# A change to a kernel

A Trainium2 kernel in raw Bass. Each change is traced through the code before it is run; then its result is given, and at the end why.

## The inputs

From the reference program:

~~~python
D_MODEL = 1024
BATCH = 1
SEQ = 512
DEPTH = 1
DEC_BATCH = 8
DEC_SEQ = 8
PAST_LEN = 4096
PAGE_SIZE = 128
D_MIX = D_MODEL
D_ATTN = D_MIX // 2
D_SSM = D_MIX - D_ATTN
HEAD_DIM = 64
N_HEADS = D_ATTN // HEAD_DIM
N_KV_HEADS = N_HEADS
ATTN_SCALE = HEAD_DIM ** -0.5
Q_BLOCK = 128
FORGET_BIAS_INIT = 3.0
SSM_GROUP = 16
N_SSM_GROUPS = D_SSM // SSM_GROUP
SSM_STATE = 64
DT_MIN = 1e-3
DT_MAX = 1e-1
N_EXPERTS = 64
TOP_K = 8
D_EXPERT = 256
D_SHARED = 256
ROUTE_SCALE = 2.5
ROUTER_BIAS_SCALE = 0.01
MOE_BLOCK = 128
RMS_EPS = 1e-6
IN_SPLITS = (D_ATTN, 2 * D_ATTN, 3 * D_ATTN, 3 * D_ATTN + N_HEADS)
D_IN = 3 * D_ATTN + N_HEADS + D_SSM
kernel_name = 'hymba_fox_s5_moe_step'
~~~

The reference program's inputs, by name, type and shape:

~~~text
x_prompt: float32 [1, 512, 1024]
x_sample: float32 [8, 8, 1024]
cache_k: float32 [1, 320, 128, 8, 64]
cache_v: float32 [1, 320, 128, 8, 64]
cache_logf: float32 [1, 320, 128, 8]
page_table: int32 [8, 32]
state_ssm_re: float32 [1, 8, 32, 64]
state_ssm_im: float32 [1, 8, 32, 64]
norm_mix_w: float32 [1, 1024]
w_in: float32 [1, 1024, 2056]
b_forget: float32 [1, 8]
q_norm_w: float32 [1, 64]
k_norm_w: float32 [1, 64]
lambda_re: float32 [1, 32, 64]
lambda_im: float32 [1, 32, 64]
log_dt: float32 [1, 32]
b_re: float32 [1, 32, 64, 16]
b_im: float32 [1, 32, 64, 16]
c_re: float32 [1, 32, 16, 64]
c_im: float32 [1, 32, 16, 64]
d_skip: float32 [1, 512]
w_glu: float32 [1, 512, 512]
b_glu: float32 [1, 512]
attn_out_norm_w: float32 [1, 512]
ssm_out_norm_w: float32 [1, 512]
w_out: float32 [1, 1024, 1024]
norm_ffn_w: float32 [1, 1024]
w_router: float32 [1, 1024, 64]
router_bias: float32 [1, 64]
w_gate_e: float32 [1, 64, 1024, 256]
w_up_e: float32 [1, 64, 1024, 256]
w_down_e: float32 [1, 64, 256, 1024]
w_gate_s: float32 [1, 1024, 256]
w_up_s: float32 [1, 1024, 256]
w_down_s: float32 [1, 256, 1024]
~~~

## The kernel

This version passes the check below. Parts that the changes do not touch are left out, as marked.

~~~python
import concourse.bass as bass
from concourse import mybir
from contextlib import ExitStack
import numpy as np
F32 = mybir.dt.float32
I32 = mybir.dt.int32
ALU = mybir.AluOpType
ACT = mybir.ActivationFunctionType
AX = mybir.AxisListType
P = 128
D = 1024
SEQ = 512
DEC_B, DEC_S = 8, 8
T_S = DEC_B * DEC_S
# ... lines 15 to 18 left out
DA = 512
HD = 64
NH = 8
HP = NH // 2
# ... lines 23 to 25 left out
GC = 16
NG = DS // GC
NS = 64
PAGE = 128
NPG = 32
# ... lines 31 to 37 left out
L = 8
NC_P = SEQ // L
NCH = T // L
# ... lines 41 to 51 left out
    sb = nc.alloc_sbuf_tensor
    m.ident = sb("ident", [P, P], F32)
# ... lines 54 to 82 left out
def project(nc, a, o, m):
    sb, sem = nc.alloc_sbuf_tensor, m.sem
# ... lines 85 to 89 left out
    m.uT = sb("uT", [P, KS, T], F32)
# ... lines 91 to 99 left out
    with (
        nc.sbuf_tensor("vec_rows", [32, P], F32) as vec_rows,
        nc.sbuf_tensor("w_in", [P, KD, D_IN], F32) as w_in,
        nc.sbuf_tensor("xn", [P, 2, D], F32) as xn,
        nc.sbuf_tensor("xT", [P, KD, T], F32) as xT,
        nc.sbuf_tensor("qkn", [P, 2, 2, DA], F32) as qkn,
        nc.sbuf_tensor("sq", [P, 2, 2 * DA], F32) as sq,
        nc.sbuf_tensor("stat", [P, 3, TT], F32) as stat,
        nc.sbuf_tensor("hstat", [P, 2, 3, 16], F32) as hstat,
        nc.sbuf_tensor("fl", [P, 3, TT * NH], F32) as fl,
        nc.psum_tensor("tr", [P, 2, 512], F32) as tr,
        nc.psum_tensor("pq", [P, 2, 512], F32) as pq,
        nc.psum_tensor("pv", [P, 512], F32) as pv,
        nc.psum_tensor("pf", [P, 512], F32) as pf,
        nc.psum_tensor("pu", [P, 2, 512], F32) as pu,
    ):
# ... lines 116 to 126 left out
        with nc.Block(no_gpsimd_drain=True) as block:
# ... lines 128 to 151 left out
            def _(act):
                for name, at, n in (("norm_mix_w", NORM_MIX, 8), ("norm_ffn_w", NORM_FFN, 8), ("attn_out_norm_w", ATTN_OUT, 4),
                                    ("ssm_out_norm_w", SSM_OUT, 4), ("b_glu", B_GLU, 4), ("d_skip", D_SKIP, 4)):
                    act.dma_start(vec_rows[at:at + n, :], a[name][0].rearrange("(k p) -> k p", p=P)).then_inc(vec_loaded, 16)
# ... lines 156 to 158 left out
                for t in range(TT):
# ... lines 160 to 163 left out
                    act.activation(sq[0:n, 0, :], m.xres[0:n, t, :], ACT.Square,
                                   accum_out=stat[0:n, 0, t:t + 1]).then_inc(sumsq_done, 1)
# ... lines 166 to 169 left out
                act.copy(m.columns[:, :], pv[:, 0:32]).then_inc(col_done, 1)
# ... lines 171 to 175 left out
                for t in range(TT):
# ... lines 177 to 182 left out
                    act.copy(m.v[0:n, t, :], pv[0:n, :]).then_inc(v_done, 1)
# ... lines 184 to 193 left out
                act.activation(fl[0:T_S, 2, PT * NH:], fl[0:T_S, 1, PT * NH:], ACT.Ln, bias=1.0).then_inc(fln_done, 1)
                for i in range(2 * KS):
                    c, part = i // 2, i % 2
                    act.wait_ge(u_mm, i + 1)
                    if part == 0:
                        act.copy(m.uT[:, c, 0:SEQ], pu[:, 0, :]).then_inc(u_done, 1)
                    else:
                        act.copy(m.uT[:, c, SEQ:T], pu[:, 1, 0:T_S]).then_inc(u_done, 1)
            @block.vector
            def _(dve):
# ... lines 204 to 210 left out
                for t in range(TT):
# ... lines 212 to 217 left out
                    for half in range(2):
                        dve.wait_ge(xn_tr, 2 * t + half + 1)
                        w = m.columns[:, NORM_MIX + 4 * half:NORM_MIX + 4 * half + 4].unsqueeze(2).to_broadcast((P, 4, n))
                        dve.tensor_tensor(xT[:, 4 * half:4 * half + 4, cols(t)],
                                          tr[:, half, :].rearrange("p (k n) -> p k n", n=P)[:, :, 0:n], w, ALU.mult).then_inc(xT_done, 1)
# ... lines 223 to 256 left out
            def _(pe):
                pe.wait_ge(vec_loaded, 16 * 11)
                pe.transpose(pv[:, 0:32], vec_rows[:, :], m.ident[0:32, 0:32]).then_inc(col_tr, 1)
                for t in range(TT):
                    n = rows(t)
                    pe.wait_ge(xn_done, t + 1)
                    for half in range(2):
                        if t >= 1:
                            pe.wait_ge(xT_done, 2 * (t - 1) + half + 1)
# ... lines 266 to 311 left out
def prompt_attention(nc, a, o, m):
    sb, sem = nc.alloc_sbuf_tensor, m.sem
    m.mixT = sb("mixT", [P, KA + KS, T], F32)
    UNITS = 2 * PT
    with (
        nc.sbuf_tensor("c_tok", [P, PT, NH], F32) as c_tok,
        nc.sbuf_tensor("neg_c", [NH, SEQ], F32) as neg_c,
        nc.sbuf_tensor("neg_c_of", [NH, NH, SEQ], F32) as neg_c_of,
        nc.sbuf_tensor("q_pair", [P, SEQ], F32) as q_pair,
        nc.sbuf_tensor("k_pair", [P, SEQ], F32) as k_pair,
        nc.sbuf_tensor("probs", [P, 2, SEQ], F32) as probs,
        nc.sbuf_tensor("probsT", [P, 2, SEQ], F32) as probsT,
        nc.sbuf_tensor("o_pair", [P, PT, P], F32) as o_pair,
        nc.sbuf_tensor("row_stat", [P, 2, 4], F32) as row_stat,
        nc.psum_tensor("ps_s", [P, 2, 512], F32) as ps_s,
        nc.psum_tensor("ps_t", [P, 2, 512], F32) as ps_t,
        nc.psum_tensor("ps_o", [P, 2, 512], F32) as ps_o,
        nc.psum_tensor("ps_c", [P, 512], F32) as ps_c,
    ):
# ... lines 331 to 334 left out
        with nc.Block(no_gpsimd_drain=True) as block:
            @block.tensor
            def _(pe):
                pe.sem_inc(s_mm, 1)
# ... lines 339 to 348 left out
                def scores(i, u):
# ... lines 350 to 379 left out
            def _(pool):
                with pool.Fori(0, HP) as i:
# ... lines 382 to 385 left out
                    pool.sem_inc(pair_staged, 1)
            @block.scalar
            def _(act):
                act.sem_inc(probs_done, 2)
                act.sem_inc(o_done, 2)
                act.wait_ge(cT_mm, 1)
                act.activation(neg_c[:, :], ps_o[0:NH, 0, :], ACT.Copy, scale=-1.0).then_inc(c_ready, 1)
                with act.Fori(0, HP) as i:
                    def output(u):
                        h, t = divmod(u, PT)
                        act.wait_ge(inv_done, i * UNITS + u + 1)
                        act.wait_ge(o_mm, i * UNITS + u + 1)
                        if u == 0:
                            act.wait_ge(oT_done, i + 1)
                        act.activation(o_pair[:, t, h * HD:(h + 1) * HD], ps_o[:, u % 2, 0:HD], ACT.Copy,
                                       scale=row_stat[:, u % 2, 3:4]).then_inc(o_done, 1)
                    for u in range(UNITS):
# ... lines 403 to 405 left out
                        act.activation(probs[:, u % 2, 0:n], ps_s[:, u % 2, 0:n], ACT.Exp, bias=row_stat[:, u % 2, 1:2],
                                       accum_out=row_stat[:, u % 2, 2:3]).then_inc(probs_done, 1)
# ... lines 408 to 411 left out
            def _(dve):
                dve.sem_inc(probsT_done, 2)
                dve.sem_inc(oT_done, 1)
                dve.sem_inc(t_mm, 2)
# ... lines 416 to 421 left out
                with dve.Fori(0, HP) as i:
# ... lines 423 to 426 left out
                    for u in range(UNITS):
# ... lines 428 to 440 left out
                        dve.reciprocal(stat[:, 3:4], stat[:, 2:3]).then_inc(inv_done, 1)
                    transposed(UNITS - 1)
                    dve.wait_ge(oT_mm, i + 1)
                    dve.tensor_copy(m.mixT[:, bass.ds(i, 1), 0:SEQ].rearrange("p a n -> p (a n)"), ps_c[:, :]).then_inc(oT_done, 1)
GB = 4
N_GB = NG // GB
def state_space(nc, a, o, m):
    sem = m.sem
# ... lines 449 to 454 left out
    with ExitStack() as scope:
        sb = lambda *args: scope.enter_context(nc.sbuf_tensor(*args))
        ps = lambda *args: scope.enter_context(nc.psum_tensor(*args))
# ... lines 458 to 493 left out
        lam_tr, lam_sb, exp_done, red_done, sin_done = sem("lam_tr"), sem("lam_sb"), sem("dt_exp"), sem("red_done"), sem("sin_done")
# ... lines 495 to 501 left out
        with nc.Block(no_gpsimd_drain=True) as block:
# ... lines 503 to 528 left out
            def _(act):
                act.sem_inc(e_sb, 1)
# ... lines 531 to 542 left out
                for k in range(KS):
                    act.copy(u_perm[:, k, :, :], m.uT[:, k, :].rearrange("p (n s) -> p s n", s=L)).then_inc(perm_done, 1)
                act.activation(w[:, 0, :], m.log_dt, ACT.Exp).then_inc(exp_done, 1)
# ... lines 546 to 549 left out
                with act.Fori(0, N_GB) as i:
# ... lines 551 to 554 left out
                    act.copy(w_12[:, :, 2, :], blk[:, :, 0:NS]).then_inc(w_sb, 1)
# ... lines 556 to 562 left out
                act.copy(t_all[:, L - 1, :, :].rearrange("p g c -> p (g c)"), ps_k[:, :]).then_inc(k7_sb, 1)
                for i, t in enumerate(range(L - 1)):
                    act.wait_ge(shift_mm, i + 1)
                    act.copy(t_all[:, t, :, :].rearrange("p g c -> p (g c)"), ps_x[:, i % 2, :]).then_inc(shift_sb, 1)
                act.drain()
                with act.Fori(0, N_GB // 2) as i:
                    for b in range(2):
                        act.wait_ge(y_mm, 2 * i + b + 1)
                        act.copy(t_blk[:, b, :, :].rearrange("p g (t c) -> p g t c", t=L),
                                 t_all[:, :, bass.ds((2 * i + b) * GB, GB), :].rearrange("p t g c -> p g t c")).then_inc(t_staged, 1)
                act.wait_ge(fin_tr, 1)
                act.copy(st_out[0:NG, 0, :], ps_x[0:NG, 1, 0:P])
                act.copy(st_out[:, 1:3, :], ps_x[:, 1, P:3 * P].rearrange("p (a x) -> p a x", a=2)).then_inc(fin_sb, 1)
# ... lines 576 to 579 left out
                for c in range(KS):
                    act.wait_ge(glu_mm, c + 1)
                    bias = m.columns[:, m.col["b_glu"] + c:m.col["b_glu"] + c + 1]
                    act.activation(m.mixT[:, KA + c, 0:SEQ], (ps_e, ps_x)[c % 2][:, 0, :], ACT.Sigmoid, bias=bias)
                    act.activation(m.mixT[:, KA + c, SEQ:T], (ps_e, ps_x)[c % 2][:, 1, 0:T_S], ACT.Sigmoid, bias=bias).then_inc(gate_done, 1)
            @block.gpsimd
            def _(pool):
# ... lines 587 to 595 left out
                pool.sem_inc(consts_c, 1)
            @block.vector
            def _(dve):
                dve.sem_inc(y_sb, 1)
# ... lines 600 to 605 left out
                dve.wait_ge(exp_done, 1)
# ... lines 607 to 636 left out
                dve.reciprocal(W(8), W(8))
# ... lines 638 to 685 left out
                dve.tensor_copy(h_start[:, NC_P:NCH, :, :].rearrange("p b w g -> p w b g"),
                                ps_x[:, 0, :].rearrange("p (w b g) -> p w b g", w=2, b=DEC_B)).then_inc(rows_sb, 1)
                with dve.Fori(0, N_GB) as i:
                    dve.wait_ge(w_tr, i + 1)
                    dve.wait_ge(e_mm, i + 1)
                    gs = bass.ds(i * GB, GB)
# ... lines 692 to 711 left out
                with dve.Fori(0, NC_P - 1) as n:
                    at = lambda tile, k: tile[:, bass.ds(n + k, 1), :, :].rearrange("p n w g -> p (n w) g")
                    step(at(h_start, 0), at(e_end, 0), at(h_start, 1))
                step(h_start[:, NC_P - 1], e_end[:, NC_P - 1], h_last[:, :, :])
                full = lambda x: x.unsqueeze(1).to_broadcast((P, DEC_B, NG))
# ... lines 717 to 723 left out
                with dve.Fori(0, N_GB) as i:
                    gs = bass.ds(i * GB, GB)
# ... lines 726 to 738 left out
                for k in range(KS):
                    dve.scalar_tensor_tensor(z_in[:, k, :, :].rearrange("p s n -> p (s n)").rearrange("p (n s) -> p s n", s=L),
                                             m.uT[:, k, :].rearrange("p (n s) -> p s n", s=L),
# ... lines 742 to 747 left out
            def _(pe):
                for done in (w_tr, e_mm, y_mm):
                    pe.sem_inc(done, 1)
                pe.wait_ge(loaded, 16 * 8)
                for i in range(2):
                    last = pe.transpose(ps_w[:, i * NG:(i + 1) * NG], lam_rows[:, i, :], m.ident[0:NG, 0:NG])
                last.then_inc(lam_tr, 1)
                pe.wait_ge(c_loaded, 16 * 8)
                for i in range(2):
                    for t in range(4):
                        last = pe.transpose(ps_x[:, i, t * P:(t + 1) * P], c_rows[:, t, i, :], m.ident[:, :])
                    last.then_inc(rows_tr, 1)
                pe.wait_ge(rows_sb, 1)
                for i in range(2):
                    for t in range(2):
                        last = pe.transpose(ps_x[:, 0, (2 * i + t) * P:(2 * i + t + 1) * P], st_rows[:, t, i, :], m.ident[:, :])
# ... lines 764 to 767 left out
                with pe.Fori(0, N_GB) as i:
                    pe.wait_ge(x_done, i + 1)
                    for g in range(GB):
                        pe.transpose(ps_w[:, g * P:(g + 1) * P], x_pow[:, 0, g, :], m.ident[:, :])
                    for g in range(GB):
                        last = pe.matmul(ps_k[:, bass.ds(i * GB * GC + g * GC, GC)], x_pow[:, 0, g, :],
                                         c_12[:, 0, bass.ds(i * GB + g, 1), :].rearrange("p a c -> p (a c)"), start=True, stop=True, skip_group_check=True)
# ... lines 775 to 777 left out
                    for g in range(GB):
                        for k in range(2):
                            at = (2 * (g % 2) + k) * NCH
                            last = pe.matmul(ps_e[:, g // 2, at:at + NCH], w_12[:, g, k:k + 2, :].rearrange("p a x -> p (a x)"),
                                             u_chunk[:, bass.ds(i * GB + g, 1), :].rearrange("p a n -> p (a n)"), start=True, stop=True)
# ... lines 783 to 785 left out
                for i, t in enumerate(range(L - 1)):
                    if i >= 2:
                        pe.wait_ge(shift_sb, i - 1)
                    at = GC * (L - 1 - t)
                    pe.matmul(ps_x[:, i % 2, :], shift_id[:, at:at + P], t_all[:, L - 1, :, :].rearrange("p g c -> p (g c)"),
# ... lines 791 to 793 left out
                pe.transpose(ps_x[0:NG, 1, 0:P], h_last[:, 0, :], m.ident[:, :])
                for i in range(2):
                    last = pe.transpose(ps_x[:, 1, (1 + i) * P:(2 + i) * P],
                                        h_last_s[:, 4 * i:4 * i + 4, :].rearrange("p b g -> p (b g)"), m.ident[:, :])
                last.then_inc(fin_tr, 1)
                with pe.Fori(0, N_GB // 2) as i:
                    for b in range(2):
# ... lines 801 to 804 left out
                        for g in range(GB):
                            out = ps_w[:, g * NCH:(g + 1) * NCH]
                            grp = bass.ds(n * GB + g, 1)
# ... lines 808 to 822 left out
RING = 8
N_RUN = NPG // RING
GRP = 4
N_GRP = NPG // GRP
PAST = NPG * PAGE
ROWS = P
def sample_attention(nc, a, o, m):
    sem = m.sem
    table = a["page_table"]
    logf_pages = a["cache_logf"][0].rearrange("n k h -> n (k h)")
    bias_scr = nc.dram_tensor("bias_scr", (DEC_B, NH, NPG, PAGE), F32, kind="Internal").ap()
    with ExitStack() as scope:
        sb = lambda *args: scope.enter_context(nc.sbuf_tensor(*args))
        ps = lambda *args: scope.enter_context(nc.psum_tensor(*args))
        k_ring = sb("k_ring", [P, RING, DA], F32)
        v_ring = sb("v_ring", [P, RING, DA], F32)
        page_row = sb("page_row", [1, DEC_B * NPG], I32)
        page_col = sb("page_col", [P, 2, 1], I32)
        seq_after = sb("seq_after", [P, P], F32)
        after = sb("after", [P, 2, NH], F32)
        bias = sb("bias", [ROWS, PAST], F32)
        head_of = sb("head_of", [NH, HP, 4, DEC_S], F32)
        query_of = sb("query_of", [DEC_S, HP, 4, DEC_S], F32)
        mask_q = sb("mask_q", [DEC_S, DEC_B, T_S], F32)
        neg_cn = sb("neg_cn", [T_S, NH], F32)
        neg_cnT = sb("neg_cnT", [NH, T_S], F32)
        bias_new = sb("bias_new", [ROWS, DEC_B, T_S], F32)
# ... lines 850 to 868 stand in the diff
        v_in = [sem(f"v_in{i}") for i in range(RING)]
        masks_done, tot_done, after_mm, suffix_done, bias_written, bias_in, bias_used = (
# ... lines 871 to 877 stand in the diff
        with nc.Block(no_gpsimd_drain=True) as block:
            @block.sync
            def _(sp):
                sp.dma_start(page_row[:, :], table.rearrange("b p -> (b p)").unsqueeze(0)).then_inc(table_in, 16)
                with nc.allow_non_contiguous_dma(reason="256 indices"):
                    sp.dma_start(page_col[:, :, :], table.rearrange("(t b) p -> (b p) t", t=2).unsqueeze(2)).then_inc(table_in, 16)
                sp.wait_ge(table_in, 32)
                def pages(cache, ring, arrived, used, b):
                    with sp.Fori(0, N_RUN) as r:
                        for i in range(RING):
                            n = b * NPG + r * RING + i
                            if i % 8 == 0:
                                _, ids = nc.values_load_multi_w_load_instructions(
                                    page_row[0:1, bass.ds(n, 8)], engines=(mybir.EngineType.SP,), min_val=0, max_val=N_POOL - 1)
                            sp.wait_ge(used, n + 1)
                            sp.dma_start(ring[:, i, :], cache[0, bass.ds(ids[i % 8], 1)].rearrange("n k h d -> (n k) (h d)")).then_inc(arrived[i], 16)
                def row_bias(b):
                    sp.wait_ge(bias_used, b)
                    for j in range(HP):
                        src = bias_scr[bass.ds(b, 1), 2 * j:2 * j + 2].rearrange("b h g k -> (b h) (g k)")
                        sp.dma_start(bias[32 * j:32 * j + 2 * DEC_S, :],
                                     src.unsqueeze(1).to_broadcast((2, DEC_S, PAST))).then_inc(bias_in, 16)
                sp.wait_ge(suffix_done, 1)
                for b in range(DEC_B):
                    t, at = b // 4, (b % 4) * NPG
                    sp.dma_start(bias_scr[b].rearrange("h g k -> g h k"), suffix[at:at + NPG, t, :, :]).then_inc(bias_written, 16)
                sp.wait_ge(bias_written, 16 * DEC_B)
                row_bias(0)
                pages(a["cache_k"], k_ring, k_in, kT_mm, 0)
                with sp.Fori(0, DEC_B - 1) as b:
                    row_bias(b + 1)
                    pages(a["cache_k"], k_ring, k_in, kT_mm, b + 1)
                    pages(a["cache_v"], v_ring, v_in, v_used, b)
                pages(a["cache_v"], v_ring, v_in, v_used, DEC_B - 1)
            @block.gpsimd
            def _(pool):
                for tile, value in ((seq_after[:, :], 1.0), (q_rows[:, :, :, :, :], 0.0), (bias[:, :], 0.0),
# ... lines 915 to 920 left out
                select(head_of[:, :, 0:2, :], ALU.not_equal, 1.0, 0, [[-2, HP], [-1, 2], [0, DEC_S]], 1)
                select(query_of[:, :, :, :].rearrange("a j e q -> a (j e) q"), ALU.not_equal, 1.0, 0, [[0, 4 * HP], [-1, DEC_S]], 1)
                select(mask_q[:, :, :], ALU.is_ge, MASKED, 0, [[-DEC_S, DEC_B], [1, T_S]], 0)
                pool.drain()
                select(seq_after[:, :].rearrange("j (b k) -> j b k", k=NPG), ALU.is_gt, 0.0, NPG, [[NPG, P // NPG], [0, NPG]], -1)
                select(mask_q[:, :, :], ALU.is_ge, MASKED, 0, [[DEC_S, DEC_B], [-1, T_S]], 1)
                pool.drain()
                pool.sem_inc(masks_done, 1)
                pool.wait_ge(table_in, 32)
                for t in range(2):
                    pool.indirect_dma_start(lf_page[:, t, :], None, logf_pages, bass.IndirectOffsetOnAxis(ap=page_col[:, t, :], axis=0),
                                            bounds_check=N_POOL - 1).then_inc(lf_in, 16)
                pool.wait_ge(q_done, 1)
# ... lines 934 to 980 stand in the diff
                dve.tensor_copy(q_rows[0:HD, :, :, 0, :], q_new[0:HD])
                dve.tensor_copy(q_rows[HD:P, :, :, 1, :], q_new[HD:P]).then_inc(q_done, 1)
                dve.wait_ge(cn_mm, 1)
                dve.tensor_scalar(neg_cn[:, :], ps_new[0:T_S, 0:NH], -1.0, None, ALU.mult).then_inc(cn_sb, 1)
                dve.wait_ge(bn_mm, 1)
                dve.tensor_copy(bias_new[:, :, :].rearrange("p b t -> p (b t)"), ps_sc[:, 0, :])
                dve.wait_ge(lf_in, 32)
                heads = lf_page.rearrange("p t (k h) -> p t h k", h=NH)
                for t in range(2):
                    for h in range(NH):
                        dve.tensor_tensor_scan(suffix[:, t, h, :], m.ones[:, :], heads[:, t, h, :], 0.0, ALU.mult, ALU.add)
                dve.drain()
                dve.tensor_copy(after[:, :, :], suffix[:, :, :, PAGE - 1]).then_inc(tot_done, 1)
                dve.wait_ge(after_mm, 1)
                dve.tensor_tensor(after[:, :, :], after[:, :, :], ps_new[:, 16:32].rearrange("p (t h) -> p t h", t=2), ALU.add)
                dve.drain()
                for t in range(2):
                    for h in range(NH):
                        last = dve.tensor_scalar(suffix[:, t, h, :], suffix[:, t, h, :], -1.0, after[:, t, h:h + 1], ALU.mult, ALU.add)
# ... lines 1000 to 1059 stand in the diff
                pe.sem_inc(v_used, RING)
                pe.sem_inc(sc_mm, 2)
                pe.sem_inc(new_mm, 1)
                pe.matmul(ps_new[0:T_S, 0:NH], m.tri_seq[:, :], m.logf[0:T_S, PT, :], start=True, stop=True).then_inc(cn_mm, 1)
                pe.wait_ge(cn_sb, 1)
                pe.transpose(ps_new[0:NH, 64:64 + T_S], neg_cn[:, :], m.ident[0:T_S, 0:T_S]).then_inc(cnT_mm, 1)
                pe.wait_ge(cnT_sb, 1)
                pe.wait_ge(masks_done, 1)
                flat = lambda x: x.rearrange("a j e q -> a (j e q)")
                pe.matmul(ps_sc[:, 0, :], flat(query_of[:, :, :, :]), mask_q[:, :, :].rearrange("q b t -> q (b t)"), start=True, stop=False)
                pe.matmul(ps_sc[:, 0, :], flat(head_of[:, :, :, :]), neg_cnT[:, :].unsqueeze(1).to_broadcast((NH, DEC_B, T_S)),
                          start=False, stop=True).then_inc(bn_mm, 1)
                pe.wait_ge(tot_done, 1)
                for t in range(2):
                    last = pe.matmul(ps_new[:, 16 + t * NH:16 + (t + 1) * NH], seq_after[:, :], after[:, t, :], start=True, stop=True)
                last.then_inc(after_mm, 1)
                def k_pages(b):
# ... lines 1077 to 1091 stand in the diff
                            last.then_inc(sc_mm, 1)
                        for i in range(RING):
                            turn(i)
                            if i % GRP == 0 and i:
                                group(i // GRP - 1)
                        group(RING // GRP - 1)
                    pe.wait_ge(new_taken, b)
                    for j in range(HP):
                        last = pe.matmul(ps_new[32 * j:32 * j + 32, 64:64 + T_S], q_now[:, j, :], m.kT[:, j, SEQ:T],
                                         start=True, stop=True, tile_position=(0, 32 * j))
                    last.then_inc(new_mm, 1)
                def v_pages(b):
                    pT_done = (pT_even, pT_odd)
                    def turn(g):
                        pe.wait_ge(pT_done[g % 2], b * (N_GRP // 2) + g // 2 + 1)
                        for k in range(GRP):
                            last = pe.transpose(ps_pT[:, g % 2, k * ROWS:(k + 1) * ROWS],
                                                probs[:, (g * GRP + k) * PAGE:(g * GRP + k + 1) * PAGE], m.ident[:, :])
                        last.then_inc(pT_mm, 1)
                    pe.wait_ge(exp_done, b + 1)
                    turn(0)
                    pe.transpose(ps_new[0:T_S, 128:256], probs[:, PAST:PAST + T_S], m.ident[:, :]).then_inc(pTn_mm, 1)
                    for g in range(N_GRP):
                        if g + 1 < N_GRP:
                            turn(g + 1)
                        pe.wait_ge(pT_done[g % 2], b * (N_GRP // 2) + g // 2 + 2)
                        if g == 0:
                            pe.wait_ge(oT_taken, b + 1)
                            pe.wait_ge(pTn_sb, b + 1)
                        for k in range(GRP):
                            n = g * GRP + k
                            pe.wait_ge(v_in[n % RING], 16 * (b * N_RUN + n // RING + 1))
                            for j in range(HP):
                                at = k * ROWS + 32 * j
                                last = pe.matmul(ps_out[32 * j:32 * j + 32, 0:P], pT[:, g % 2, at:at + 32], v_ring[:, n % RING, j * P:(j + 1) * P],
                                                 start=(n == 0), stop=False, skip_group_check=True, tile_position=(0, 32 * j))
                            last.then_inc(v_used, 1)
                    for j in range(HP):
                        last = pe.matmul(ps_out[32 * j:32 * j + 32, 0:P], pT_new[:, 32 * j:32 * j + 32], m.v[0:T_S, PT, j * P:(j + 1) * P],
                                         start=False, stop=True, skip_group_check=True, tile_position=(0, 32 * j))
                    last.then_inc(out_mm, 1)
                def out_transpose(b):
                    pe.wait_ge(o_rows_done, b + 1)
                    pe.transpose(ps_new[:, 256:256 + ROWS], o_rows[:, :], m.ident[:, :]).then_inc(oT_mm, 1)
                k_pages(0)
                with pe.Fori(0, DEC_B - 1) as b:
                    k_pages(b + 1)
                    v_pages(b)
                    out_transpose(b)
                v_pages(DEC_B - 1)
                out_transpose(DEC_B - 1)
BLK = 64
PAIR = P // BLK
MAX_BLK = PAIR * (T * TOPK // P + NE) + 2 * PAIR
TAB = 2 * P
assert MAX_BLK + 4 * PAIR <= TAB
RING_W = 4
def mix_and_route(nc, a, o, m):
    sem = m.sem
    m.h_dram = nc.dram_tensor("h_dram", (T, D), F32, kind="Internal").ap()
    m.acc = nc.dram_tensor("acc_dram", (T + P, D), F32, kind="Internal").ap()
    psb = nc.alloc_sbuf_tensor
    m.pos = psb("pos", [P, TT, NE], F32)
    m.gate_parts = psb("gate_parts", [P, TT, NE, 3], mybir.dt.bfloat16)
    m.exp_tab = psb("exp_tab", [1, TAB], I32)
# ... lines 1157 to 1160 left out
    with ExitStack() as scope:
        sb = lambda *args: scope.enter_context(nc.sbuf_tensor(*args))
# ... lines 1163 to 1190 left out
        ps = scope.enter_context(nc.psum_tensor("ps_e8", [P, 8, 512], F32))
        sq = (m.kT, m.qT)
        hT = m.mixT
        actT = m.uT
# ... lines 1195 to 1205 left out
        with nc.Block(no_gpsimd_drain=True) as block:
# ... lines 1207 to 1226 left out
            def _(pool):
# ... lines 1228 to 1233 left out
                pool.sem_inc(iota_done, 1)
            @block.scalar
            def _(act):
# ... lines 1237 to 1240 left out
                for t in range(TT):
                    n = rows(t)
                    act.wait_ge(x1_done, t + 1)
                    act.activation(h_row[0:n, t % 2, :], m.xres[0:n, t, :], ACT.Square, accum_out=st[0:n, 0, t:t + 1]).then_inc(ss_done, 1)
# ... lines 1245 to 1250 left out
                for t in range(TT):
# ... lines 1252 to 1254 left out
                    act.activation(score[0:n, t, :], ps[0:n, 7, t * NE:(t + 1) * NE], ACT.Sigmoid).then_inc(score_done, 1)
                for f in range(2):
                    act.wait_ge(gu_mm, f + 1)
                    b = 4 * f
                    act.activation(actT[:, f, 0:SEQ], ps[:, b, :], ACT.Silu)
                    act.activation(actT[:, f, SEQ:T], ps[:, b + 1, 0:T_S], ACT.Silu).then_inc(silu_done, 1)
            @block.vector
            def _(dve):
                tt = dve.tensor_tensor
                dve.wait_ge(ms_mm, 1)
                for i in range(2):
                    dve.tensor_scalar(inv[:, i, 0:SEQ], ps[:, i, :], 1.0 / DA, EPS, ALU.mult, ALU.add)
                    last = dve.tensor_scalar(inv[:, i, SEQ:T], ps[:, 2, i * T_S:(i + 1) * T_S], 1.0 / DA, EPS, ALU.mult, ALU.add)
                last.then_inc(ms_done, 1)
                dve.wait_ge(root_done, 1)
                dve.reciprocal(inv, inv)
# ... lines 1271 to 1276 left out
                for t in range(TT):
                    n = rows(t)
                    dve.wait_ge(o_mm, t + 1)
                    tt(m.xres[0:n, t, :], m.xres[0:n, t, :], ps[0:n, 3 + 2 * (t % 2):5 + 2 * (t % 2), :].rearrange("p a n -> p (a n)"), ALU.add).then_inc(x1_done, 1)
# ... lines 1281 to 1283 left out
                    dve.reciprocal(st[0:n, 0, t:t + 1], st[0:n, 2, t:t + 1])
# ... lines 1285 to 1290 left out
                    for half in range(2):
                        dve.wait_ge(tr_mm, 2 * t + half + 1)
                        c = m.col["norm_ffn"] + 4 * half
                        w = m.columns[:, c:c + 4].unsqueeze(2).to_broadcast((P, 4, n))
                        tt(hT[:, 4 * half:4 * half + 4, cols(t)], ps[:, half, :].rearrange("p (k n) -> p k n", n=P)[:, :, 0:n], w, ALU.mult).then_inc(hT_done, 1)
                dve.wait_ge(iota_done, 1)
                for t in range(TT):
# ... lines 1298 to 1310 left out
                    dve.tensor_reduce(gsum[0:n, 0, t:t + 1], gate[0:n, t, :], AX.X, ALU.add)
                    dve.drain()
                    dve.reciprocal(gsum[0:n, 1, t:t + 1], gsum[0:n, 0, t:t + 1])
# ... lines 1314 to 1328 left out
                dve.tensor_copy(count, ps[:, 3, TT * NE:(TT + 1) * NE])
# ... lines 1330 to 1365 left out
                for row in (order, first):
                    tt(tmp, small_no, row, ALU.subtract)
# ... lines 1368 to 1372 left out
                    tt(row, row, tmp, ALU.add)
# ... lines 1374 to 1379 left out
                for t in range(TT):
                    tt(m.pos[:, t, :], ps[:, 3, t * NE:(t + 1) * NE], tmp, ALU.add)
# ... lines 1382 to 1392 left out
                for i, row in ((0, exp_row[:, :]), (3, order)):
                    tt(found[:, i:i + 3, :], hits[:, 0:3, :], row.unsqueeze(1).to_broadcast((P, 3, NE)), ALU.mult)
# ... lines 1395 to 1397 left out
                dve.tensor_reduce(entry[:, :], found[:, :, :], AX.X, ALU.add)
# ... lines 1399 to 1403 left out
                dve.tensor_copy(tab_i[:, 0:4, :].rearrange("o a n -> o (a n)"), ps[0:1, 5, :])
                dve.tensor_copy(tab_i[:, 4:6, :].rearrange("o a n -> o (a n)"), ps[0:1, 6, 0:2 * P]).then_inc(route_done, 1)
# ... lines 1406 to 1418 left out
                for f in range(2):
                    dve.wait_ge(silu_done, f + 1)
                    tt(actT[:, f, 0:SEQ], actT[:, f, 0:SEQ], ps[:, 4 * f + 2, :], ALU.mult)
                    tt(actT[:, f, SEQ:T], actT[:, f, SEQ:T], ps[:, 4 * f + 1, 64:64 + T_S], ALU.mult).then_inc(act_done, 1)
                for t in range(TT):
                    n = rows(t)
                    dve.wait_ge(dn_mm, t + 1)
                    tt(m.xres[0:n, t, :], m.xres[0:n, t, :], ps[0:n, 2 * (t % 2):2 * (t % 2) + 2, :].rearrange("p a n -> p (a n)"), ALU.add).then_inc(acc_done, 1)
            @block.tensor
            def _(pe):
                for i in range(2):
                    pe.wait_ge(sq_done, i + 1)
                    for k in range(4):
                        pe.matmul(ps[:, i, :], m.ones[:, :], sq[i][:, k, 0:SEQ], start=(k == 0), stop=(k == 3))
# ... lines 1433 to 1437 left out
                def transposes(t):
                    n = rows(t)
                    pe.wait_ge(xn2, t + 1)
                    for half in range(2):
                        if t >= 1:
                            pe.wait_ge(hT_done, 2 * (t - 1) + half + 1)
# ... lines 1444 to 1500 left out
def experts(nc, a, o, m):
    sem = m.sem
# ... lines 1503 to 1508 left out
    with ExitStack() as scope:
        sb = lambda *args: scope.enter_context(nc.sbuf_tensor(*args))
# ... lines 1511 to 1548 left out
        with nc.Block(no_gpsimd_drain=True) as block:
            @block.sync
            def _(sp):
                def gate_up(e, s):
                    sp.dma_start(w_gu[:, s, 0, :, :], w_gate[0, bass.ds(e, 1)].rearrange("e (p k) n -> p (e k) n", k=KD)).then_inc(w_in[s], 16)
                    sp.dma_start(w_gu[:, s, 1, :, :], w_up[0, bass.ds(e, 1)].rearrange("e (p k) n -> p (e k) n", k=KD)).then_inc(w_in[s], 16)
                def down(e, s):
                    sp.dma_start(w_dn[:, s, :, :], w_down[0, bass.ds(e, 1)].rearrange("e (p j) n -> p (e j) n", j=2)).then_inc(w_in[s], 16)
                for s in range(RING_W):
# ... lines 1558 to 1560 left out
                    if s:
                        sp.wait_ge(w_in[s - 1], 48)
                        sp.sem_inc(w_ready, 1)
                    down(expert, s)
                with sp.Fori(1, n_rounds) as r:
                    for s in range(RING_W):
# ... lines 1567 to 1572 left out
                        sp.sem_inc(w_ready, 1)
# ... lines 1574 to 1576 left out
                sp.sem_inc(w_ready, 1)
# ... lines 1578 to 1587 left out
            def _(pool):
                pool.sem_inc(scattered, 2)
# ... lines 1590 to 1596 left out
                pool.sem_inc(const_done, 1)
                def gather(b, n_idx, use):
                    pool.wait_ge(idx_done, n_idx)
                    pool.sem_inc(pool_turns, 1)
# ... lines 1601 to 1605 left out
                with pool.Fori(0, n_loops) as i:
                    for u in range(2):
# ... lines 1608 to 1611 left out
                        for h in range(PAIR):
                            pool.sem_inc(pool_turns, 1)
# ... lines 1614 to 1617 left out
                        pool.sem_inc(scattered, 1)
            @block.scalar
            def _(act):
                act.sem_inc(y_act, 1)
                def xT(b, tr, free):
                    act.wait_ge(tr_mm, tr)
                    act.copy(xgT[:, b, 0:4, :].rearrange("p k n -> p (k n)"), ps_xT[:, 0, :]).then_inc(xT_act, 1)
# ... lines 1625 to 1636 left out
            def _(dve):
                dve.sem_inc(y_dve, 1)
# ... lines 1639 to 1646 left out
                def select(n):
# ... lines 1648 to 1650 left out
                    for h in range(PAIR):
                        at = bass.ds(experts_of[h], 1)
# ... lines 1653 to 1697 left out
            def _(pe):
# ... lines 1699 to 1707 left out
                def transposes(b, got, taken):
                    pe.wait_ge(gathered[b], got)
                    for half in range(2):
                        if taken is not None:
                            pe.wait_ge((xT_act, xT_dve)[half], taken)
# ... lines 1713 to 1761 left out
    def sem(name):
        m.sems.append(nc.alloc_semaphore(name))
        return m.sems[-1]
    m.sem = sem
# ... lines 1766 to 1789 left out
~~~

## The check

Each version is built for the chip and then run in the instruction-level simulator with its race detector on. The run must end, and the outputs must be finite and agree with the reference within bounds. A version can fail by a data race, a semaphore race, a deadlock, NaN or inf, wrong values, a read of memory that it has not written, or a refusal by the build. The simulator fills memory that was never written with NaN and refuses most reads of bytes that still belong to an earlier tile. The race detector takes semaphore waits and drains, with what follows from them, as order. Queue order serves between TensorE's matmuls and transposes, except in the row-tile case below; on another engine it does not order a compute instruction's write after an earlier compute instruction's read, whatever the distance. It also counts as data races, when nothing orders them, two engines on one PSUM bank and 32-partition quadrant, reads included; two matmuls from different row tiles of one tiling mode into one bank and quadrant; and two Pool instructions in which different Q7 cores both read or both write the same 16 partitions, the cores being counted from each operand's start partition. A wait on an engine's compute instruction covers its earlier compute instructions. Most reads of SBUF or PSUM bytes last written under another tensor's name are refused, padding included.

## Change 1, to the kernel above

~~~diff
--- before.py
+++ after.py
@@ -850,19 +850,19 @@
         q_rows = sb("q_rows", [P, DEC_B, HP, 4, DEC_S], F32)
         q_now = sb("q_now", [P, HP, 4 * DEC_S], F32)
         kT_grp = sb("kT_grp", [P, 2, HP, GRP * PAGE], F32)
-        scores = sb("scores", [ROWS, PAST + T_S], F32)
+        scores = sb("scores", [ROWS, 2, PAST + T_S], F32)
         probs = sb("probs_s", [ROWS, PAST + T_S], F32)
         g_max = sb("g_max", [ROWS, N_GRP + 1], F32)
-        row = sb("row", [ROWS, 4], F32)
-        pT = sb("pT", [P, 2, GRP * ROWS], F32)
+        row = sb("row", [ROWS, 2, 4], F32)
+        pT = m.uT[:, :, :].rearrange("p a n -> p (a n)")[:, 0:2 * GRP * ROWS].rearrange("p (g n) -> p g n", g=2)
         pT_new = sb("pT_new", [T_S, ROWS], F32)
         o_rows = sb("o_rows", [ROWS, P], F32)
-        ps_kT = ps("ps_kT", [P, 2, 512], F32)
+        ps_kT = ps("ps_kT", [P, GRP, 512], F32)
         ps_sc = ps("ps_sc", [P, 2, 512], F32)
-        ps_pT = ps("ps_pT", [P, 2, 512], F32)
         ps_new = ps("ps_new", [P, 512], F32)
         ps_out = ps("ps_out", [P, 512], F32)
-        lf_page = scores[:, 0:2 * PAGE * NH].rearrange("p (t x) -> p t x", t=2)
+        ps_pT = ps_kT[:, 0:2, :]
+        lf_page = scores[:, 0, 0:2 * PAGE * NH].rearrange("p (t x) -> p t x", t=2)
         suffix = probs[:, 0:2 * PAGE * NH].rearrange("p (t h k) -> p t h k", t=2, h=NH)
         table_in, lf_in = sem("table_in"), sem("lf_in")
         k_in = [sem(f"k_in{i}") for i in range(RING)]
@@ -871,7 +871,7 @@
             sem(x) for x in ("masks_done", "tot_done", "after_mm", "suffix_done", "bias_written", "bias_in", "bias_used"))
         cn_mm, cn_sb, cnT_mm, cnT_sb, bn_mm, q_done = (sem(x) for x in ("cn_mm", "cn_sb", "cnT_mm", "cnT_sb", "bn_mm", "q_done"))
         q_ready = sem("q_ready")
-        kT_mm, kT_even, kT_odd, sc_mm, sc_taken = sem("kT_mm"), sem("kT_even"), sem("kT_odd"), sem("sc_mm"), sem("sc_taken")
+        kT_mm, kT_act, kT_dve, sc_mm, sc_taken = sem("kT_mm"), sem("kT_act"), sem("kT_dve"), sem("sc_mm"), sem("sc_taken")
         new_mm, new_taken, max_neg, exp_done = sem("new_mm"), sem("new_taken"), sem("max_neg"), sem("exp_done")
         pT_mm, pT_even, pT_odd, pTn_mm, pTn_sb = sem("pT_mm"), sem("pT_even"), sem("pT_odd"), sem("pTn_mm"), sem("pTn_sb")
         v_used, out_mm, o_rows_done, oT_mm, oT_taken = sem("v_used"), sem("out_mm"), sem("o_rows_done"), sem("oT_mm_s"), sem("oT_taken")
@@ -934,47 +934,53 @@
                 with pool.Fori(0, DEC_B) as b:
                     pool.wait_ge(new_mm, b + 1)
                     pool.tensor_copy(q_now[:, :, :], q_rows[:, bass.ds(b, 1), :, :, :].rearrange("p b j e q -> p (b j) (e q)")).then_inc(q_ready, 1)
-            def kT_copy(eng, copy, parity, done, b, r, i):
+            ACT_PAGES = (0, 1, 3)
+            def kT_copy(eng, copy, done, b, r, i):
                 n = b * NPG + r * RING + i
                 eng.wait_ge(kT_mm, n + 1 + RING)
-                if i % GRP < 2:
+                if i % GRP == (0 if done is kT_act else 2):
                     eng.wait_ge(sc_mm, b * N_GRP + r * (RING // GRP) + i // GRP + 1)
                 g, at = (i // GRP) % 2, (i % GRP) * PAGE
-                copy(kT_grp[:, g, :, at:at + PAGE], ps_kT[:, parity, :].rearrange("p (a n) -> p a n", a=HP)).then_inc(done, 1)
+                copy(kT_grp[:, g, :, at:at + PAGE], ps_kT[:, i % GRP, :].rearrange("p (a n) -> p a n", a=HP)).then_inc(done, 1)
             def pT_copy(eng, copy, parity, done, b, r, g):
                 eng.wait_ge(pT_mm, b * N_GRP + r * (RING // GRP) + g + 1)
                 eng.wait_ge(v_used, b * NPG + r * RING + g * GRP + RING - GRP)
                 copy(pT[:, parity, :], ps_pT[:, parity, :]).then_inc(done, 1)
             @block.scalar
             def _(act):
-                act.sem_inc(kT_even, 1)
+                act.sem_inc(kT_act, len(ACT_PAGES))
                 act.sem_inc(pT_even, 1)
                 act.wait_ge(cnT_mm, 1)
                 act.copy(neg_cnT[:, :], ps_new[0:NH, 64:64 + T_S]).then_inc(cnT_sb, 1)
                 def k_copies(b):
                     with act.Fori(0, N_RUN) as r:
-                        for i in range(0, RING, 2):
-                            kT_copy(act, act.copy, 0, kT_even, b, r, i)
-                def exps(b):
+                        for i in range(RING):
+                            if i % GRP in ACT_PAGES:
+                                kT_copy(act, act.copy, kT_act, b, r, i)
+                def exps(b, h):
                     act.wait_ge(max_neg, b + 1)
                     act.wait_ge(out_mm, b)
-                    act.activation(probs[:, :], scores[:, :], ACT.Exp, bias=row[:, 1:2], accum_out=row[:, 2:3]).then_inc(exp_done, 1)
+                    act.activation(probs[:, :], scores[:, h, :], ACT.Exp, bias=row[:, h, 1:2], accum_out=row[:, h, 2:3]).then_inc(exp_done, 1)
                 def p_copies(b):
                     act.wait_ge(pTn_mm, b + 1)
                     act.copy(pT_new[:, :], ps_new[0:T_S, 128:256]).then_inc(pTn_sb, 1)
                     with act.Fori(0, N_RUN) as r:
                         for g in range(0, RING // GRP, 2):
                             pT_copy(act, act.copy, 0, pT_even, b, r, g)
-                k_copies(0)
-                exps(0)
-                with act.Fori(0, DEC_B - 1) as b:
+                def turn(b, h):
                     k_copies(b + 1)
                     p_copies(b)
-                    exps(b + 1)
+                    exps(b + 1, 1 - h)
+                k_copies(0)
+                exps(0, 0)
+                turn(0, 0)
+                with act.Fori(0, DEC_B // 2 - 1) as c:
+                    for h in (1, 0):
+                        turn(c * 2 + (2 - h), h)
                 p_copies(DEC_B - 1)
             @block.vector
             def _(dve):
-                for done in (kT_odd, pT_odd, oT_taken):
+                for done in (kT_dve, pT_odd, oT_taken):
                     dve.sem_inc(done, 1)
                 dve.wait_ge(masks_done, 1)
                 q_new = m.qT[:, :, SEQ:T].rearrange("p a (b i) -> p b a i", i=DEC_S)
@@ -1000,60 +1006,62 @@
                 last.then_inc(suffix_done, 1)
                 dve.wait_ge(bias_written, 16 * DEC_B)
                 dve.sem_inc(sc_taken, 2)
-                def k_copies(b):
+                def k_copies(b, h):
                     with dve.Fori(0, N_RUN) as r:
-                        for i in range(1, RING, 2):
-                            kT_copy(dve, dve.tensor_copy, 1, kT_odd, b, r, i)
-                            g = i // GRP - 1
-                            if i % GRP == 1 and g >= 0:
-                                group(b, r, g)
-                        group(b, r, RING // GRP - 1)
-                def group(b, r, g):
+                        for g in range(RING // GRP):
+                            kT_copy(dve, dve.tensor_copy, kT_dve, b, r, g * GRP + 2)
+                            if g:
+                                group(b, h, r, g - 1)
+                        group(b, h, r, RING // GRP - 1)
+                def group(b, h, r, g):
                     at = r * RING * PAGE + g * GRP * PAGE
                     if g == 0:
                         dve.wait_ge(bias_in, 16 * HP * (b + 1))
-                        dve.wait_ge(exp_done, b)
                     dve.wait_ge(sc_mm, b * N_GRP + r * (RING // GRP) + g + 3)
                     cols_ = bass.ds(at, GRP * PAGE)
-                    dve.tensor_tensor(scores[:, cols_], ps_sc[:, g % 2, :], bias[:, cols_], ALU.add).then_inc(sc_taken, 1)
-                    dve.drain()
-                    dve.tensor_reduce(g_max[:, bass.ds(r * (RING // GRP) + g, 1)], scores[:, cols_], AX.X, ALU.max)
-                def softmax(b):
+                    dve.tensor_tensor(scores[:, h, cols_], ps_sc[:, g % 2, :], bias[:, cols_], ALU.add).then_inc(sc_taken, 1)
+                    dve.drain()
+                    dve.tensor_reduce(g_max[:, bass.ds(r * (RING // GRP) + g, 1)], scores[:, h, cols_], AX.X, ALU.max)
+                def maximum(b, h):
                     dve.wait_ge(new_mm, b + 2)
-                    dve.tensor_tensor(scores[:, PAST:PAST + T_S], ps_new[:, 64:64 + T_S], bias_new[:, bass.ds(b, 1), :].rearrange("p b t -> p (b t)"),
+                    dve.tensor_tensor(scores[:, h, PAST:PAST + T_S], ps_new[:, 64:64 + T_S], bias_new[:, bass.ds(b, 1), :].rearrange("p b t -> p (b t)"),
                                       ALU.add).then_inc(new_taken, 1)
                     dve.drain()
-                    dve.tensor_reduce(g_max[:, N_GRP:N_GRP + 1], scores[:, PAST:PAST + T_S], AX.X, ALU.max)
+                    dve.tensor_reduce(g_max[:, N_GRP:N_GRP + 1], scores[:, h, PAST:PAST + T_S], AX.X, ALU.max)
                     dve.drain()
                     dve.sem_inc(bias_used, 1)
-                    dve.tensor_reduce(row[:, 0:1], g_max[:, :], AX.X, ALU.max)
-                    dve.drain()
-                    dve.tensor_scalar(row[:, 1:2], row[:, 0:1], -1.0, None, ALU.mult).then_inc(max_neg, 1)
+                    dve.tensor_reduce(row[:, h, 0:1], g_max[:, :], AX.X, ALU.max)
+                    dve.drain()
+                    dve.tensor_scalar(row[:, h, 1:2], row[:, h, 0:1], -1.0, None, ALU.mult).then_inc(max_neg, 1)
                 def p_copies(b):
                     with dve.Fori(0, N_RUN) as r:
                         for g in range(1, RING // GRP, 2):
                             pT_copy(dve, dve.tensor_copy, 1, pT_odd, b, r, g)
-                def output(b):
+                def output(b, h):
                     dve.wait_ge(exp_done, b + 1)
-                    dve.reciprocal(row[:, 3:4], row[:, 2:3])
+                    dve.reciprocal(row[:, h, 3:4], row[:, h, 2:3])
                     dve.drain()
                     dve.wait_ge(out_mm, b + 1)
-                    dve.tensor_scalar(o_rows[:, :], ps_out[:, 0:P], row[:, 3:4], None, ALU.mult).then_inc(o_rows_done, 1)
+                    dve.tensor_scalar(o_rows[:, :], ps_out[:, 0:P], row[:, h, 3:4], None, ALU.mult).then_inc(o_rows_done, 1)
                     dve.wait_ge(oT_mm, b + 1)
                     oT = ps_new[:, 256:256 + ROWS].rearrange("p (a e q) -> p a e q", a=HP, e=4)
                     for e in range(2):
                         rs = slice(e * HD, e * HD + HD)
                         last = dve.tensor_copy(m.mixT[rs, 0:HP, bass.ds(SEQ + b * DEC_S, DEC_S)], oT[rs, :, e, :])
                     last.then_inc(oT_taken, 1)
-                k_copies(0)
-                softmax(0)
-                with dve.Fori(0, DEC_B - 1) as b:
-                    k_copies(b + 1)
+                def turn(b, h):
+                    k_copies(b + 1, 1 - h)
+                    maximum(b + 1, 1 - h)
                     p_copies(b)
-                    output(b)
-                    softmax(b + 1)
+                    output(b, h)
+                k_copies(0, 0)
+                maximum(0, 0)
+                turn(0, 0)
+                with dve.Fori(0, DEC_B // 2 - 1) as c:
+                    for h in (1, 0):
+                        turn(c * 2 + (2 - h), h)
                 p_copies(DEC_B - 1)
-                output(DEC_B - 1)
+                output(DEC_B - 1, 1)
             @block.tensor
             def _(pe):
                 pe.sem_inc(kT_mm, RING)
@@ -1077,15 +1085,20 @@
                     with pe.Fori(0, N_RUN) as r:
                         def turn(i):
                             pe.wait_ge(k_in[i], 16 * (b * N_RUN + r + 1))
-                            pe.wait_ge((kT_even, kT_odd)[i % 2], (b * N_RUN + r) * (RING // 2) + i // 2 + 1)
+                            group_no = b * N_GRP + r * (RING // GRP) + i // GRP
+                            if i % GRP in ACT_PAGES:
+                                pe.wait_ge(kT_act, group_no * len(ACT_PAGES) + ACT_PAGES.index(i % GRP) + 1)
+                            else:
+                                pe.wait_ge(kT_dve, group_no + 1)
                             for j in range(HP):
-                                last = pe.transpose(ps_kT[:, i % 2, j * P:(j + 1) * P], k_ring[:, i, j * P:(j + 1) * P], m.ident[:, :])
+                                last = pe.transpose(ps_kT[:, i % GRP, j * P:(j + 1) * P], k_ring[:, i, j * P:(j + 1) * P], m.ident[:, :])
                             last.then_inc(kT_mm, 1)
                         def group(g):
                             pe.wait_ge(q_ready, b + 1)
                             pe.wait_ge(sc_taken, b * N_GRP + r * (RING // GRP) + g + 1)
-                            for half in (kT_even, kT_odd):
-                                pe.wait_ge(half, (b * N_RUN + r) * (RING // 2) + (g + 1) * (GRP // 2) + 1)
+                            group_no = b * N_GRP + r * (RING // GRP) + g
+                            pe.wait_ge(kT_act, group_no * len(ACT_PAGES) + 2 * len(ACT_PAGES))
+                            pe.wait_ge(kT_dve, group_no + 2)
                             for j in range(HP):
                                 last = pe.matmul(ps_sc[32 * j:32 * j + 32, g % 2, :], q_now[:, j, :], kT_grp[:, g % 2, j, :],
                                                  start=True, stop=True, tile_position=(0, 32 * j))
~~~

### Trace

1. The hunks, in order.
- Allocations: `scores` gains a half index (`[ROWS, 2, PAST + T_S]`), `row` likewise. `pT` becomes a view of `m.uT`. `ps_kT` grows to GRP = 4 banks and `ps_pT` becomes `ps_kT[:, 0:2, :]`. `lf_page` moves to `scores[:, 0, ...]`.
- Semaphores: `kT_even`, `kT_odd` become `kT_act`, `kT_dve`.
- Copies and ScalarE: pages 0, 1, 3 of a group go to ScalarE, page 2 to VectorE, from bank `i % GRP`. `kT_act` starts at 3. `exps` takes h. The loop is unrolled by two.
- VectorE: one kT copy per group. `wait_ge(exp_done, b)` is removed. `maximum(b + 1)` moves ahead of `p_copies(b)`.
- TensorE: new waits on `kT_act` and `kT_dve`; transposes go to bank `i % GRP`.

2. Space. PSUM: `ps_kT` 4 + `ps_sc` 2 + `ps_new` 1 + `ps_out` 1 = 8 banks, which fits. SBUF per partition: `scores` grows by 4160 × 4 = 16640 bytes, `row` by 16, and `pT` gives back 4096, net 12560. The persistent allocations are in lines left out, so the total cannot be formed.

3. The `pT` view. `m.uT` is `[P, KS, T]`; with KS = 4 and T = 576 a row has 2304 elements and the view takes 1024. `pT_copy` writes it under the name `uT` before the matmul reads it, guarded by `pT_done[g % 2] >= ... + 2`. The earlier readers are in the previous block. `lf_page` is written and read as `scores` half 0, as before.

4. kT counts. With G = `group_no`, page 0 waits for `kT_act >= 3G + 1`. With the start value 3, that is copy number 3G − 2, page 0 of group G − 1, the last reader of bank 0. G = 0 needs 1, met at once; G = 1 needs 4, the first copy. Page 3 needs 3G + 3, copy 3G, page 3 of G − 1. Page 2 needs `kT_dve >= G + 1`, the copy of G − 1. `group` needs 3G + 6, all three copies of G, and `kT_dve >= G + 2`. For G = 63 that is 195 = 3 + 3 × 64. The counts agree.

5. Overwriting `kT_grp`. Each engine's first page of a group (0 for ScalarE, 2 for VectorE) waits `sc_mm >= G + 1`; with start 2 that is the matmul of group G − 2, the reader of the same half. Later ScalarE pages stand behind that wait.

6. Is there a cycle? TensorE per run: turns 0 to 4, `group(0)`, turns 5 to 7, `group(1)`. VectorE: copy of page 2, copy of page 6, `group(0)`, `group(1)`. TensorE's `group(0)` of the next run needs `sc_taken` from VectorE's `group(0)`, which needs page 6 transposed earlier. Nothing waits backwards. Loop indices: c = 0 gives b = 1 (h = 1), 2 (h = 0); c = 2 gives 5, 6. So h = b % 2, and the final `output(7, 1)` matches.

7. Banks 0 and 1 shared by `ps_kT` and `ps_pT`, K to P direction. `turn(0)` of `v_pages(b)` writes bank 0 after `group(1)` of `k_pages(b + 1)` waited for all kT copies of the last group. Closed by `kT_act >= 3G + 6`.

8. P to K direction. `k_pages(b + 2)` writes banks 0 and 1 after `v_pages(b)` waited `pT_done[g % 2] >= 4b + g // 2 + 2`. For b = 0, g = 7: `pT_odd >= 5`, start 1 plus four copies. For g = 6, `pT_even >= 5` likewise. Both readers have completed.

9. The removed `exp_done` wait. `k_copies(b + 1, 1 - h)` overwrites the half last read by `exps(b - 1)`. VectorE ran `output(b - 1)` in the previous turn, with `wait_ge(exp_done, b)`, so the read is complete. For b = 0 half 1 is fresh. `row[:, h, 1:2]` is covered by the same wait. `row[:, h, 2:3]`, written by `exps(b + 1)`, was read by the `reciprocal` in `output(b - 1)`, which is drained and precedes `max_neg >= b + 2`. `probs` is guarded by `out_mm >= b`.

10. The moved `maximum` reads `ps_new[:, 64:128]` on all 128 partitions. `ps_new` is one bank. The Trainium skill, page "PSUM — Partial Sum Buffer", states that two engines on one bank and quadrant collide even at disjoint columns, reads against reads included. Question: who else touches `ps_new` at that time?

11. Before the change, `softmax(b + 1)` followed `output(b)`, whose waits on `out_mm` and `oT_mm` placed it after TensorE's transpose into `ps_new[0:T_S, 128:256]` and after ScalarE's `pT_new` copy (`pTn_sb`). The next TensorE write in `k_pages` was held by its `new_taken >= b`, with b there the argument of that `k_pages`.

12. After the change, take b = 0. TensorE ends `k_pages(1)` with the matmuls into `ps_new[..., 64:128]`, raising `new_mm` to 3. VectorE's `maximum(1, 1)` waits `new_mm >= 3` and reads the bank, then raises `new_taken` to 2. TensorE enters `v_pages(0)`: `wait_ge(exp_done, 1)`, met long before since `exps(0, 0)` precedes ScalarE's `k_copies(1)`; `turn(0)` waits `pT_even >= 1`, the start value; then `pe.transpose(ps_new[0:T_S, 128:256], probs[:, PAST:PAST + T_S], ...)` writes partitions 0 to 63, quadrants 0 and 1.

13. Does any wait cover that VectorE read? TensorE's last `new_taken` wait was `>= 1`, the read in `maximum(0, 0)`. Its `sc_taken` and `kT_dve` waits name VectorE instructions before `maximum(1, 1)`. `exp_done >= 1` follows only `max_neg >= 1`. In the other direction, VectorE waited on `new_mm`, which precedes the transpose, and not on `pTn_mm`. The transpose and the `tensor_tensor` read touch one bank and quadrants 0 and 1 with no order between them.

14. Second pair. ScalarE's `act.copy(pT_new[:, :], ps_new[0:T_S, 128:256])` waits only `pTn_mm >= 1` and is also unordered against the same VectorE read. In the first pass, `maximum(0, 0)` is followed on TensorE by `k_pages(1)`, whose `new_taken >= 1` wait closes it, so b = 0's turn is the first exposure. `out_transpose(0)` waits `o_rows_done`, which comes after `maximum(1, 1)` on VectorE, and is safe.

15. Weighing. The copy counts, the bank alias and the halves of `scores` close. The SBUF growth of 12560 bytes cannot be summed and leaves some chance of a build refusal, though moving `pT` into `uT` suggests room was made. The missing order of steps 12 to 14 holds on every schedule, since no semaphore links the accesses. The forecast is a PSUM bank conflict on `ps_new` between TensorE's transpose in `v_pages(0)` and VectorE's read in `maximum(1, 1)`, reported as a data race.

Verdict before the run: it fails with a data race (chance of passing: 6 in 100).

### Result

The version failed with a data race.

~~~text
PsumBankConflict: PSUM bank conflict (core 0): DVE READ(ps_new) and the earlier PE WRITE(ps_new) both use PSUM bank 6, partitions 0-31, and nothing orders them: the earlier instruction is PE instruction #1146 and engine DVE is only synchronized with PE instructions through #1141.
Prior Instruction I-3938 :  PE Matmult out=[dt.float32@ps_new_set+128:[[512, 64], [1, 128]]] in=[dt.float32@ident_set:[[128, 128], [1, 128]], dt.float32@probs_s_set+4096:[[4160, 128], [1, 64]]] start_tensor_calc=True stop_tensor_calc=True is_transpose=True tile_size=(128, 64) tile_position=(0, 0)  update:S[pTn_mm]++1
Current Instruction I-3306 : DVE TensorTensor wait:S[new_mm]>=3 out=[dt.float32@scores_set+8256:[[8320, 128], [1, 64]]] in=[dt.float32@ps_new_set+64:[[512, 128], [1, 64]], dt.float32@bias_new_set+64:[[512, 128], [1, 64]]] op=AluOpType.add  update:S[new_taken]++1
~~~

## Trying a fix

Steps 12 and 13: `maximum(1, 1)`, waiting `new_mm>=3`, reads bank 6 unordered against `v_pages(0)`'s `pTn_mm` transpose, PE #1146; DVE knows PE through #1141. The move also exposes `output(6)`'s copies to `v_pages(7)`'s transpose. TensorE needs `new_taken >= b + 2` in the loop and `oT_taken` earlier.

~~~diff
--- before.py
+++ after.py
@@ -1124,4 +1124,5 @@
                     pe.wait_ge(exp_done, b + 1)
                     turn(0)
+                    pe.wait_ge(oT_taken, b + 1)
                     pe.transpose(ps_new[0:T_S, 128:256], probs[:, PAST:PAST + T_S], m.ident[:, :]).then_inc(pTn_mm, 1)
                     for g in range(N_GRP):
@@ -1130,5 +1131,4 @@
                         pe.wait_ge(pT_done[g % 2], b * (N_GRP // 2) + g // 2 + 2)
                         if g == 0:
-                            pe.wait_ge(oT_taken, b + 1)
                             pe.wait_ge(pTn_sb, b + 1)
                         for k in range(GRP):
@@ -1150,4 +1150,5 @@
                 with pe.Fori(0, DEC_B - 1) as b:
                     k_pages(b + 1)
+                    pe.wait_ge(new_taken, b + 2)
                     v_pages(b)
                     out_transpose(b)
~~~

`maximum(b + 1)` raises `new_taken` to b + 2 before VectorE needs anything from `v_pages(b)`, so the wait closes the conflict without a cycle; b = 6 needs 8, the last count. `oT_taken >= 8` places `output(6)` before the final transpose. No space changes. Later `k_pages` waits on `kT_act` and `kT_dve` cover the other `ps_new` readers. The remaining risk is a fault later in the run that the first stop hid. Chance of passing: 86 in 100.

The patched version passed the check.

The run confirms that the two waits cycle nowhere and that no second fault remains in the simulator; the patched version was not run on a chip. The patch cures the fault. `new_taken >= b + 2` also holds `turn(0)` back until the first instruction of `maximum(b + 1)` has completed, although only the `ps_new` transpose needs the wait. The moved `oT_taken` wait was not tested alone, so its need rests on the code.

## Why change 1 failed

The rule is the one from the Trainium skill page "PSUM — Partial Sum Buffer" in step 10: two engines may not use one bank and quadrant unordered, even at disjoint columns. The change moved the read, now in `maximum(b + 1)`, ahead of `output(b)`, and it thereby lost the waits on `out_mm` and `oT_mm` that had put it after the `pTn_mm` transpose of `v_pages(b)`.

On a chip an overlap would raise `PSUM_COLLISION` and can give the reader wrong data, as that page states; not run.

The trace in hindsight. The forecast was right. Steps 12 and 13 decided it, naming the pair in the message and `new_mm >= 3`.

Step 14's second pair, ScalarE's `pT_new` copy against the same read, is gone in the patched version: the copy waits `pTn_mm`, which now follows `new_taken`. The trace missed the last trip: no `k_pages` stands between `out_transpose(6)` and `v_pages(7)`, and `exp_done >= 8` no longer follows `output(6)`, so the last transpose was unordered against its `oT` reads (not run).

Step 3 took KS = 4, T = 576 and the order of blocks from left-out lines. The space doubt of steps 2 and 15 is settled, since the version built. The patched version keeps the counts and aliases of steps 3 to 9.

To carry over. When a PSUM read or write is moved in an engine's loop, list every other engine's access to the same bank and quadrants, whatever the columns, and find the wait that now orders each pair. Check the peeled last trip separately, since waits that covered the steady trips may be absent there.
